# A change to a kernel

A Trainium2 kernel in Tile for eight cores. Each change is traced through the code before it is run; then its result is given, and at the end why.

## The inputs

From the reference program:

~~~python
D_MODEL = 1024
BATCH = 1
SEQ = 1024
DEPTH = 1
GDN_HEADS = 4
GDN_DK = 128
GDN_DV = 128
CONV_WIDTH = 4
GLA_HEADS = 4
GLA_DK = 128
GLA_DV = 256
GLA_GATE_RANK = 16
GLA_TAU = 16.0
CHUNK = 64
D_FF = 4 * D_MODEL
EPS = 1e-6
GDN_QK = GDN_HEADS * GDN_DK
GDN_V = GDN_HEADS * GDN_DV
GLA_QK = GLA_HEADS * GLA_DK
GLA_V = GLA_HEADS * GLA_DV
IN_SPLITS = (GDN_QK, GDN_QK, GDN_V, GDN_V, GDN_HEADS, GDN_HEADS,
             GLA_QK, GLA_QK, GLA_V, GLA_V, GLA_GATE_RANK,
             D_MODEL, D_MODEL)
IN_COLS = sum(IN_SPLITS)
kernel_name = 'hybrid_gdn_gla_sqrelu_sandwich'
_drawn_inputs = setup_float32
def setup_float32(seed: int = 0) -> dict:
    key = jax.random.key(0)
    ks = jax.random.split(key, 20)
    f32 = jnp.float32
    L, D = DEPTH, D_MODEL
    def normal(k, shape, scale):
        return jax.random.normal(k, shape, f32) * scale
    def gain(k, shape):
        return 1.0 + 0.02 * jax.random.normal(k, shape, f32)
    x = jax.random.normal(ks[0], (BATCH, SEQ, D), f32)
    w_in = normal(ks[1], (L, D, IN_COLS), D ** -0.5)
    conv_w = normal(ks[2], (L, CONV_WIDTH, 2 * GDN_QK + GDN_V), CONV_WIDTH ** -0.5)
    a_log = jnp.log(jax.random.uniform(ks[3], (L, GDN_HEADS), f32, 1.0, 16.0))
    dt = jnp.exp(jax.random.uniform(ks[4], (L, GDN_HEADS), f32, np.log(1e-3), np.log(1e-1)))
    dt_bias = dt + jnp.log(-jnp.expm1(-dt))
    gdn_norm = gain(ks[5], (L, GDN_DV))
    gla_gate_w2 = normal(ks[6], (L, GLA_GATE_RANK, GLA_QK), GLA_GATE_RANK ** -0.5)
    gla_gate_b = normal(ks[7], (L, GLA_QK), 0.01)
    gla_norm = gain(ks[8], (L, GLA_DV))
    w_out_a = normal(ks[9], (L, GDN_V, D), GDN_V ** -0.5)
    w_out_b = normal(ks[10], (L, GLA_V, D), GLA_V ** -0.5)
    w_o = normal(ks[11], (L, D, D), D ** -0.5)
    norm_mix_pre = gain(ks[12], (L, D))
    norm_mix_post = gain(ks[13], (L, D))
    norm_mlp_pre = gain(ks[14], (L, D))
    norm_mlp_post = gain(ks[15], (L, D))
    w_mlp_up = normal(ks[16], (L, D, D_FF), D ** -0.5)
    w_mlp_down = normal(ks[17], (L, D_FF, D), D_FF ** -0.5)
    return {'x': x, 'w_in': w_in, 'conv_w': conv_w, 'a_log': a_log, 'dt_bias': dt_bias,
            'gdn_norm': gdn_norm, 'gla_gate_w2': gla_gate_w2, 'gla_gate_b': gla_gate_b,
            'gla_norm': gla_norm, 'w_out_a': w_out_a, 'w_out_b': w_out_b, 'w_o': w_o,
            'norm_mix_pre': norm_mix_pre, 'norm_mix_post': norm_mix_post,
            'norm_mlp_pre': norm_mlp_pre, 'norm_mlp_post': norm_mlp_post,
            'w_mlp_up': w_mlp_up, 'w_mlp_down': w_mlp_down}
def setup_float32(seed=0):
    import zlib
    import numpy as np
    out = dict(_drawn_inputs(seed))
    spreads = {}
    factors = {'gdn_norm': 17.31,
     'gla_gate_b': 8.0,
     'gla_norm': 20.397,
     'norm_mix_post': 3.685,
     'norm_mlp_pre': 13.608,
     'norm_mlp_post': 17.882}
    for name, (base, spread) in spreads.items():
        noise = np.random.default_rng([zlib.crc32(name.encode()), seed]).standard_normal(out[name].shape)
        drawn = base * np.exp(spread * noise) if base else spread * noise
        out[name] = __import__('jax').numpy.asarray(drawn.astype(out[name].dtype))
    for name, factor in factors.items():
        out[name] = (out[name] * factor).astype(out[name].dtype)
    return out
def setup_inputs():
    return {k: jnp.asarray(v).astype(jnp.bfloat16) for k, v in setup_float32(0).items()}
~~~

## The kernel

This version passes the check below. Parts that the changes do not touch are left out, as marked.

~~~python
import numpy as np
import ml_dtypes
from concourse import bass, mybir
from concourse.libnrt import PhysicalAddress, logical_to_physical_core_id
BF = mybir.dt.bfloat16
F32 = mybir.dt.float32
ALU = mybir.AluOpType
ACT = mybir.ActivationFunctionType
P = 128
NEG = -1.0e30
EPS = 1e-6
G4 = ("core_b", "hbm")
def input_shard_spec():
    return {
        "w_mlp_up": (None, None, G4),
        "w_mlp_down": (None, G4, None),
        "gla_gate_w2": (None, None, G4),
        "gla_gate_b": (None, G4),
        "a_log": (None, G4),
        "dt_bias": (None, G4),
    }
def bf16_constants():
    p = np.arange(P)[:, None]
    f = np.arange(P)[None, :]
    blocks = {}
    blocks["ident"] = (p == f) * 1.0
# ... lines 27 to 40 left out
def tail_constants():
    p = np.arange(P)[:, None]
    f = np.arange(P)[None, :]
    x = np.arange(132)[None, :] - 3
    sel = ((x % 4 == 0) & (x // 4 == p % 32)) * 1.0
    return (p // 4 == f // 4).astype(np.float32), sel.astype(ml_dtypes.bfloat16)
def row_constants():
    z, o = np.zeros(P), np.ones(P)
    both = np.stack([o, o])
    dec = np.stack([z, o])
    eye = np.eye(2)
    sgn = np.array([[1.0], [-1.0]])
    reset = (np.arange(512) % P != 0) * 1.0
    mask = np.stack([np.zeros(512), reset])
    return np.concatenate([both, dec, eye, sgn], axis=1).astype(np.float32), mask.astype(ml_dtypes.bfloat16)
def kernel(tc, ins, outs):
# ... lines 57 to 60 left out
    V, S, T, GP, SY = nc.vector, nc.scalar, nc.tensor, nc.gpsimd, nc.sync
# ... lines 62 to 70 left out
    NOSYNC = mybir.DependencyInfo(mybir.DependencyClass.NoSync, mybir.DependencyReason.DATA)
    with tc.sbuf_pool(name="sb", bufs=1) as pool, tc.psum_pool(name="ps", bufs=1) as pp:
        def sb(shape, dt, name, **k):
            return pool.tile(shape, dt, name=name, **k)
        def mm_ps(name, shape=(P, 512), dt=F32):
            return pp.tile(list(shape), dt, name=name, tag="mm", bufs=3)
        def gd_ps(name, shape=(P, 512), dt=F32):
            return pp.tile(list(shape), dt, name=name, tag="gd", bufs=5)
        table = {"load": None, "ops": []}
        def act_phase(set_name):
            p = S.preload_act_table_set(set_name)
            for o in table["ops"]:
                tc.add_manual_dep(p.ins, o, NOSYNC, reason="act table")
            table["load"], table["ops"] = p.ins, []
        def A(out, in_, func, **k):
            i = S.activation(out, in_, func, **k)
            tc.add_manual_dep(i.ins, table["load"].name, NOSYNC, reason="act table")
            table["ops"].append(i.ins.name)
            return i
        def rsqrt_act(out, in_, scale, eps_t, bias=0.0, tmp=None):
            A(tmp, in_, ACT.Ln, bias=eps_t, scale=scale)
            A(out, tmp, ACT.Exp, scale=-0.5, bias=bias)
        LNEXP, SILU = "natural_log_exp_and_others", "silu_and_others"
# ... lines 94 to 101 left out
        r_out = [sb([P, 8, 256], BF, f"r_out{t}") for t in range(4)]
# ... lines 103 to 105 left out
        with cctx as cc:
# ... lines 107 to 110 left out
            def arms():
                for arm in tc.SwitchCoreId([mybir.EngineType.Pool], n=128):
                    me = arm.logical % 8
                    base = arm.logical - me
                    def dst(ap, r, sem):
                        pa = PhysicalAddress.from_phys(
                            logical_to_physical_core_id(base + r, arm.node_id_4, trn_type="TRN2"))
                        return bass.Dst(ap, rid=pa.rid, pnc=pa.pnc, write_sem=sem.sem)
                    yield me, dst
            def scatter4(tile, whole, src, slot):
                sem = sem_of[id(tile)]
                for me, dst in arms():
                    g0, m = me // 4 * 4, me % 4
                    cc.remote_dma_fused([bass.RemoteDMATransfer(
                        dma_engine_mask=0xF << (4 * j), srcs=[src(m, j)],
                        dsts=[dst(slot(m), g0 + j, sem)], alu_op=bass.HOSTGEN_ALU_COPY) for j in range(4)], local_sem=sent)
                posted.append((16, whole))
                cc.wait_inc(sem, 16, acquire=[tile[:]])
            cb = sb([P, carr.shape[1]], BF, "cb")
            cr = sb([2, rarr.shape[1]], F32, "cr")
            def C(n, w=P):
                return cb[:, coff[n]:coff[n] + w]
# ... lines 133 to 197 left out
            def to_f32(src, shape, name):
                t = sb(shape, F32, name)
                GP.tensor_copy(t[:], src)
                return t
# ... lines 202 to 208 left out
            def keep_warm(n, name):
                pw = mm_ps(name)
                for i in range(n):
                    T.matmul(pw[:], zw[:, 0:P], zw[:], start=True, stop=True)
            with tc.manual_schedule(engines={eng.PE, eng.DVE, eng.Activation}):
# ... lines 214 to 218 left out
                def rs(t):
                    rsqrt_act(rsx[:, t:t + 1], ssx[:, t:t + 1], 1.0 / 1024, eps_t, tmp=tmpx[:, t:t + 1])
                def sqv(t):
                    V.scalar_tensor_tensor(ht[t][:], xt[t][:], 1.0, xt[t][:], op0=ALU.mult, op1=ALU.mult, accum_out=ssx[:, t:t + 1])
                def sqa(t):
                    S.activation(ht[t][:], xt[t][:], ACT.Square, accum_out=ssx[:, t:t + 1])
                tps = [gd_ps(f"tp{i}", (P, 2, 512), BF) for i in range(4)]
                def norm(t):
                    V.tensor_scalar(ht[t][:], xt[t][:], rsx[:, t:t + 1], None, op0=ALU.mult)
                    for k in range(8):
                        T.transpose(tps[k // 2][:, k % 2, t * P:(t + 1) * P], ht[t][:, k * P:(k + 1) * P], ident)
# ... lines 230 to 243 left out
                for k in range(8):
                    if k not in (3, 5, 7):
                        V.tensor_scalar(hT[:, k, :], tps[k // 2][:, k % 2, :], wpre_f[:, k:k + 1], None, op0=ALU.mult)
                    else:
                        S.activation(hT[:, k, :], tps[k // 2][:, k % 2, :], ACT.Copy, scale=wpre_f[:, k:k + 1])
# ... lines 249 to 256 left out
                def proj_mm(ps, w, lo, ks, width=P):
                    for k in ks:
                        T.matmul(ps[0:width, :], w[:, k, lo:lo + width], hT[:, k, :], start=(k == 0), stop=(k == 7))
# ... lines 260 to 267 left out
                V.tensor_scalar(rows[0][:], pjs[0:2, :], rc[:, 1:2], r_sgn, op0=ALU.add, op1=ALU.mult)
                V.tensor_scalar(rsx[0:3, 4:5], rsx[0:3, 4:5], flag[0:3, :], None, op0=ALU.mult)
                V.tensor_scalar(hh[:], xh[:], rsx[0:3, 4:5], None, op0=ALU.mult)
                ps1 = mm_ps("pj1")
                proj_mm(ps1, wa[1], 0, range(4))
# ... lines 273 to 286 left out
                def halo(s, ph):
                    for k in range(8):
                        T.matmul(ph[:, 0:3], wa[s][:, k, :], hTh[:, k, :], start=(k == 0), stop=(k == 7))
                    V.tensor_copy(raw[s][:, 0:3], ph[:, 0:3])
                def conv(s, pc, taps=range(4)):
                    for jj in taps:
                        T.matmul(pc[:], dg[:, s * 4 + jj, :], raw[s][:, jj:jj + 512], start=(jj == 0), stop=(jj == 3))
# ... lines 294 to 296 left out
                V.scalar_tensor_tensor(rows[2][:], rows[0][:], 0.0, rows[1][:], op0=ALU.min, op1=ALU.subtract)
                V.tensor_scalar(rows[2][:], rows[2][:], ea[:], None, op0=ALU.mult)
                R = rows[0]
                V.tensor_tensor_scan(R[:], r_mask[0:2, :], rows[2][:], 0.0, op0=ALU.mult, op1=ALU.add)
# ... lines 301 to 308 left out
                sg = sb([P, 512], BF, "sg")
                def sigmoid(i, pc, out=None):
                    if i == 0:
                        A(tf[:], pc[:], ACT.Exp, scale=-1.0)
                    elif i == 1:
                        A(tf[:], tf[:], ACT.Ln, bias=one_t)
                    else:
                        A(out[:], tf[:], ACT.Exp, scale=-1.0)
# ... lines 317 to 329 left out
                gcol = colv[:, 0:8].rearrange("p (c a) -> p c a", a=2)[:, :, 1]
                def dec_mm(pd, sel_, mask, part):
                    if part == 0:
                        T.matmul(pd[:].rearrange("p c t -> p (c t)"), sel_, R[:], start=True, stop=False)
                    else:
                        T.matmul(pd[:], ident, C(mask).unsqueeze(1).broadcast_to((P, 4, P)), start=False, stop=True)
                def dec_sub(i, pd):
                    d = sb([P, 4, P], F32, "dtmp", tag=["vk", "xh"][i])
                    V.tensor_tensor(d[:], pd[:], gcol.unsqueeze(2).broadcast_to((P, 4, P)), op=ALU.subtract)
                    return d
# ... lines 340 to 357 left out
                D = [sb([P, 4, P], BF, f"D{i}") for i in range(2)]
                A(D[0][:], dt0[:], ACT.Exp)
                kq = sb([P, 4, 2, P], BF, "kq")
                aq = sb([P, 4, 2, P], BF, "aq")
                ch4 = lambda t: t[:].rearrange("p (c t) -> p c t", c=4)
                V.tensor_tensor(kq[:, :, 0, :], ch4(qkv[1]), ch4(rn), op=ALU.mult)
                def attn_mm(i, pk):
                    for c in range(4):
                        T.matmul(pk[:, c, :], kq[:, c, 0, :], kq[:, c, i, :], start=True, stop=True)
# ... lines 367 to 375 left out
                for l in range(7):
                    (V if l < 2 else GP).tensor_tensor(cn[:, l, :, :], aq[:, :, 0, :], C(f"lev{l}").unsqueeze(1).broadcast_to((P, 4, P)), op=ALU.mult)
                    if l == 0:
                        XT = sb([P, 4, P], BF, "XT", bufs=2)
# ... lines 380 to 388 left out
                pdc = sb([P, 8], F32, "pdc")
                fl = lambda t: t[:].rearrange("p c t -> p (c t)")
                gk = sb([P, 8, 64], BF, "gk", tag="gk")
                gq = sb([P, 8, 64], BF, "gq")
# ... lines 393 to 403 left out
                H = {}
                def fillers():
# ... lines 406 to 432 left out
                    def pv_mm(pv, t2, t, ks):
                        for k in ks:
                            T.matmul(pv[:, t, :], hT[:, k, (2 * t2 + t) * P:(2 * t2 + t + 1) * P], wv[:, k, :], start=(k == 0), stop=(k == 7))
# ... lines 436 to 490 left out
                    yield
                    sprev = None
                    for c in range(8):
                        h0 = 64 * (c % 2)
# ... lines 495 to 546 left out
                def fill(n=1):
                    for _ in range(n):
                        next(gen, None)
                fill(2)
                pX = gd_ps("pX", (P, 4, P))
# ... lines 552 to 554 left out
                X = sb([P, 4, P], BF, "X", bufs=2)
                hs = [slice(0, 2), slice(2, 4)]
                def evac2(s, out, in_):
                    if s == 0:
                        V.tensor_copy(out, in_)
                    else:
                        S.activation(out, in_, ACT.Copy)
# ... lines 562 to 564 left out
                for l in range(1, 7):
                    M = sb([P, 4, P], BF, "M", bufs=2)
# ... lines 567 to 574 left out
                    fill(1)
                    Xn = sb([P, 4, P], BF, "X", bufs=2) if l < 6 else None
                    XTn = sb([P, 4, P], BF, "XT", bufs=2)
                    def upd(old, lhs, rhs, new, name):
                        pxs = []
                        for s in range(2):
                            px = gd_ps(name, (P, 2, P))
                            if s == 1:
                                T.matmul(px[:], ident, old[:, hs[s], :], start=True, stop=False)
                            for c in range(2):
                                T.matmul(px[:, c, :], lhs[:, 2 * s + c, :], rhs[:, 2 * s + c, :], start=(s == 0), stop=(s == 0 or c == 1))
                            pxs.append(px)
                        V.tensor_tensor(new[:, hs[0], :], pxs[0][:], old[:, hs[0], :], op=ALU.add)
                        S.activation(new[:, hs[1], :], pxs[1][:], ACT.Copy)
# ... lines 589 to 593 left out
                    X, XT = Xn, XTn
                vk = H["vk"]
                uw = sb([P, 4, 2, P], BF, "uw2")
                MT = sb([P, 4, P], BF, "MT", tag="D0")
# ... lines 598 to 615 left out
                Z = sb([P, 4, 2, P], BF, "Z", tag="dg")
                GP.memset(Z[:, 0, 0, :], 0.0)
                GP.tensor_copy(Z[:, 0, 1, :], ident)
                for c in range(4):
# ... lines 620 to 626 left out
                    else:
                        V.tensor_copy(st[:, 0:P], pz[:, 0, :])
                while "state" not in H:
                    fill(1)
                sem = sem_of[id(r_st)]
# ... lines 632 to 642 left out
                def zr_mm(i, ks):
                    w_, lo = ((wr, 0), (wr, P), (wa[3], 0))[i]
                    if i not in pzr:
                        pzr[i] = mm_ps(f"pjr{i}")
                    proj_mm(pzr[i], w_, lo, ks)
                def zr_out(i):
                    gi = (1, 2, 0)[i]
                    A(zr[i][:], pzr[i][:], ACT.Silu)
                    V.tensor_scalar(zr[i][:], zr[i][:], gnw_f[:, gi:gi + 1], None, op0=ALU.mult)
                qd = sb([P, 4, P], BF, "qd")
                GP.tensor_tensor(qd[:], kq[:, :, 1, :], H["egr"][:], op=ALU.mult)
# ... lines 654 to 668 left out
                V.copy_predicated(at[:], C("gmask").bitcast(mybir.dt.uint16).unsqueeze(1).broadcast_to((P, 4, P)), pat[:])
                pg = gd_ps("pg", (P, 3, P))
                for c in range(1, 4):
                    T.matmul(pg[:, c - 1, :], Z[:, c, 1, :], qe[:, c, :], start=True, stop=True)
                S.activation(qg[:, 1:4, :], pg[:], ACT.Copy)
                zr_mm(1, range(4, 8))
                zr_out(1)
                po = gd_ps("po")
                for c in range(4):
                    T.matmul(po[:, c * P:(c + 1) * P], uw[:, c, 0, :], aq[:, c, 1, :], start=(c == 0), stop=False)
                    if c > 0:
                        T.matmul(po[:, c * P:(c + 1) * P], Z[:, c, 0, :], qe[:, c, :], start=False, stop=False)
                pob = [gd_ps("pob0"), gd_ps("pob1")]
                for e in range(2):
                    for t in range(4):
                        o = pob[e][:, t * P:(t + 1) * P]
                        T.matmul(o, vt[:, t, e * P:(e + 1) * P], at[:, t, :], start=(t == 0), stop=False)
                        for c in (2 * t, 2 * t + 1):
                            if c > 0:
                                T.matmul(pob[e][:, c * 64:(c + 1) * 64], sbf[:, c - 1, e * P:(e + 1) * P], qde[:, c, :], start=False, stop=False)
                zr_mm(2, range(8))
                zr_out(2)
                act_phase(LNEXP)
                V.tensor_scalar(sin[:], r_st[:], flag[:], None, op0=ALU.mult)
                for e in range(2):
                    for t in range(4):
                        T.matmul(pob[e][:, t * P:(t + 1) * P], sin[:, P + e * P:P + (e + 1) * P], fl(qgl)[:, t * P:(t + 1) * P], start=False, stop=(t == 3))
                for c in range(4):
                    T.matmul(po[:, c * P:(c + 1) * P], sin[:, 0:P], qg[:, c, :], start=False, stop=(c == 3))
                hTo = sb([P, 8, 4, 32], BF, "hTo", tag="b")
                GP.tensor_copy(hTo[:], hT[:].rearrange("p k (t f) -> p k t f", t=4)[:, :, :, bass.ds(head * 32, 32)])
                tg = sb([P, 4, 512], BF, "tg")
                pgs = {}
                def gate_mm(i, ks):
                    if i not in pgs:
                        pgs[i] = mm_ps(f"pjg{i}")
                    for k in ks:
                        T.matmul(pgs[i][:], hTo[:, k, :, :].rearrange("p t f -> p (t f)"), wg[i][:, k, :], start=(k == 0), stop=(k == 7))
                ya = sb([P, 4, 4, 32], BF, "ya", tag="kdt")
                yb = sb([P, 4, 2, 4, 32], BF, "yb", tag="ax")
                psb, psa = gd_ps("psob"), gd_ps("psoa")
                sqs, gz = [], []
                for i, p_ in enumerate((*pob, po)):
                    sq_ = sb([P, 512], BF, "sq2", tag=["rn", "rn", "sgq2"][i], bufs=[2, 2, 1][i])
                    S.activation(sq_[:], p_[:], ACT.Square)
                    g = sb([P, 512], BF, "gz", tag=["gk", "gq", "qd"][i])
                    V.tensor_tensor(g[:], p_[:], zr[i][:], op=ALU.mult)
                    sqs.append(sq_)
                    gz.append(g)
                gate_mm(2, range(4))
                T.matmul(psb[:], ones, sqs[0][:], start=True, stop=False)
                T.matmul(psb[:], ones, sqs[1][:], start=False, stop=True)
                gate_mm(2, range(4, 6))
                T.matmul(psa[:], ones, sqs[2][:], start=True, stop=True)
                rb = sb([P, 512], BF, "rb", tag="sg")
                ra = sb([P, 512], BF, "ra", tag="M", bufs=2)
                rsqrt_act(rb[:], psb[:], 1.0 / 256, eps_t, tmp=tf[:])
                tfa = sb([P, 512], F32, "tfa", tag="kq")
                rsqrt_act(ra[:], psa[:], 1.0 / 128, eps_t, tmp=tfa[:])
                perm = lambda t: t[:].rearrange("p (t j f) -> p t j f", t=4, j=4)
                for e in range(2):
                    V.tensor_tensor(yb[:, :, e, :, :].rearrange("p j t f -> p t j f"), perm(gz[e]), perm(rb), op=ALU.mult)
                scatter4(r_yb, yb[:], lambda m, j: yb[:, j, :, :, :].rearrange("p e t f -> p (e t f)"),
                         lambda m: r_yb[:, m, :, :].rearrange("p e t -> p (e t)"))
                V.tensor_tensor(ya[:].rearrange("p j t f -> p t j f"), perm(gz[2]), perm(ra), op=ALU.mult)
                scatter4(r_ya, ya[:], lambda m, j: ya[:, j, :, :].rearrange("p t f -> p (t f)"), lambda m: r_ya[:, m, :])
                gate_mm(2, range(6, 8))
                act_phase(SILU)
                for i in (0, 3, 1):
                    gate_mm(i, range(8))
                for i in (2, 0, 3, 1):
                    A(tg[:, i, :], pgs[i][:], ACT.Tanh, scale=0.5)
                act_phase(LNEXP)
                wo = []
                wor = ins["w_o"][0].rearrange("(k p) n -> p k n", p=P)
                for i in range(2):
                    t = sb([P, 4, 1024], BF, f"wo{i}", tag=f"wg{i}")
                    SY.dma_start(out=t[:], in_=wor[:, 4 * i:4 * i + 4, :])
                    wo += [t[:, k, :] for k in range(4)]
                wup = []
                for tag, n in (("cn", 3), ("wa2", 1), ("wa3", 1), ("xg", 1), ("vk", 1), ("kq", 1)):
                    t = sb([P, n, 1024], BF, f"wup_{tag}", tag=tag)
                    SY.dma_start(out=t[:], in_=ins["w_mlp_up"][0].rearrange("(k p) n -> p k n", p=P)[:, len(wup):len(wup) + n, :])
                    wup += [t[:, k, :] for k in range(n)]
                wd = []
                wdr = ins["w_mlp_down"][0].rearrange("(k p) n -> p k n", p=P)
                for i, (tag, n) in enumerate((("wa0", 1), ("wa1", 1), ("wk", 1), ("wq", 1), ("wv", 2), ("wr", 2))):
                    t = sb([P, n, 1024], BF, f"wd{i}", tag=tag)
                    SY.dma_start(out=t[:], in_=wdr[:, len(wd):len(wd) + n, :])
                    wd += [t[:, k, :] for k in range(n)]
                xown, wpost = [], []
                for n in range(2):
                    t = sb([P, 512], BF, f"xown{n}", tag=["egr", "at"][n])
                    for q in range(4):
                        SY.dma_start(out=t[32 * q:32 * q + 32, :], in_=xd[bass.ds(half * 512 + head * 32 + q * 128, 32), n * 512:(n + 1) * 512])
                    xown.append(t)
                for n in range(2):
                    t = sb([P, 512], BF, f"wpost{n}", tag=["ex0", "wg3"][n])
                    SY.dma_start(out=t[:], in_=ins["norm_mix_post"][0:1, n * 512:(n + 1) * 512].broadcast_to((P, 512)))
                    wpost.append(t)
                wpq = sb([P, 256], BF, "wpq", tag="ex2")
                for q in range(4):
                    SY.dma_start(out=wpq[bass.ds(q, 32, step=4), :], in_=ins["norm_mlp_post"][0:1, q * 256:(q + 1) * 256].broadcast_to((32, 256)))
                grp = sb([P, P], F32, "grp", tag="ex3")
                SY.dma_start(out=grp[:], in_=cg_dram[:, :])
                sel4 = sb([P, 132], BF, "sel4", tag="ex1")
                SY.dma_start(out=sel4[:], in_=cs_dram[:, :])
                mgT = sb([P, 8, P], BF, "mgT", tag="dg")
                s8 = sb([P, 12], F32, "s8")
                x2 = sb([P, 1024], F32, "x2", tag="sbf")
                h2 = sb([P, 1024], BF, "h2", tag="vt")
                hc = [slice(0, 512), slice(512, 1024)]
                pmo = [gd_ps("pmo0"), gd_ps("pmo1")]
                mg = [sb([P, 512], BF, f"mg{n}", tag=f"D{n}") for n in range(2)]
                def merge_b(n):
                    pb_ = mm_ps("pb_")
                    for i in range(8):
                        T.matmul(pb_[:], r_yb[:, i // 2, i % 2, :], wob[i][:, n * 512:(n + 1) * 512], start=(i == 0), stop=(i == 7))
                    m2 = sb([P, 512], BF, "m2", tag=["raw2", "qkv2"][n])
                    V.scalar_tensor_tensor(m2[:], tg[:, 2 + n, :], 1.0, pb_[:], op0=ALU.add, op1=ALU.mult)
                    return m2
                def merge_a(n, m2):
                    pa_ = mm_ps("pa_")
                    for i in range(4):
                        T.matmul(pa_[:], r_ya[:, i, :], woa[:, i, n * 512:(n + 1) * 512], start=(i == 0), stop=(i == 3))
                    m1 = sb([P, 512], BF, "m1", tag=f"raw{n}")
                    V.scalar_tensor_tensor(m1[:], tg[:, n, :], 1.0, pa_[:], op0=ALU.add, op1=ALU.mult)
                    V.tensor_tensor(mg[n][:], m1[:], m2[:], op=ALU.add)
                def flip(n):
                    pt = gd_ps("ptm", (P, 4, P), BF)
                    for k in range(4):
                        T.transpose(pt[:, k, :], mg[n][:, k * P:(k + 1) * P], ident)
                    S.activation(mgT[:, 4 * n:4 * n + 4, :], pt[:], ACT.Copy)
                def wo_mm(ks, ns):
                    for k in ks:
                        for n in ns:
                            T.matmul(pmo[n][:], mgT[:, k, :], wo[k][:, n * 512:(n + 1) * 512], start=(k == 0), stop=(k == 7))
                m2 = merge_b(0)
                merge_a(0, m2)
                m2 = merge_b(1)
                flip(0)
                merge_a(1, m2)
                wo_mm(range(4), (0, 1))
                flip(1)
                wo_mm(range(4, 8), (0,))
                wo_mm(range(4, 8), (1,))
                keep_warm(8, "warm1")
                for n in range(2):
                    S.activation(h2[:, hc[n]], pmo[n][:], ACT.Square, scale=0.5, accum_out=s8[:, n:n + 1])
                    V.tensor_tensor(x2[:, hc[n]], pmo[n][:], wpost[n][:], op=ALU.mult)
                V.tensor_tensor(s8[:, 2:3], s8[:, 0:1], s8[:, 1:2], op=ALU.add)
                rsqrt_act(s8[:, 4:5], s8[:, 2:3], 1.0 / 1024, eps_t, bias=lnh_t, tmp=s8[:, 3:4])
                h2T = [sb([P, 4, P], BF, f"h2T{n}", tag=f"qkv{n}") for n in range(2)]
                pts = []
                for n in range(2):
                    V.scalar_tensor_tensor(h2[:, hc[n]], x2[:, hc[n]], s8[:, 4:5], xown[n][:], op0=ALU.mult, op1=ALU.add)
                    pt = gd_ps("pth", (P, 4, P), BF)
                    for k in range(4):
                        T.transpose(pt[:, k, :], h2[:, (4 * n + k) * P:(4 * n + k + 1) * P], ident)
                    pts.append(pt)
                for n in range(2):
                    V.tensor_tensor(h2T[n][:], pts[n][:], pre[:, 1, 4 * n:4 * n + 4].unsqueeze(2).broadcast_to((P, 4, P)), op=ALU.mult)
                    sem = sem_of[id(r_h2[n])]
                    for me, dst in arms():
                        g0, m = me // 4 * 4, me % 4
                        cc.remote_dma_fused([bass.RemoteDMATransfer(
                            dma_engine_mask=0xFFFF, srcs=[h2T[n][:]],
                            dsts=[dst(r_h2[n][:, (m - j - 1) % 4, :, :], g0 + j, sem) for j in range(4) if j != m],
                            alu_op=bass.HOSTGEN_ALU_COPY)], local_sem=sent)
                    posted.append((16, h2T[n][:]))
                    cc.wait_inc(sem, 48, acquire=[r_h2[n][:]])
                x2d = nc.dram_tensor("x2d", [P, 1024], F32)
                x2q = sb([P, 4, 256], F32, "x2q", tag="wg2")
                for n in range(2):
                    V.scalar_tensor_tensor(x2[:, hc[n]], x2[:, hc[n]], s8[:, 4:5], xown[n][:], op0=ALU.mult, op1=ALU.add)
                SY.dma_start(out=x2d[:, :], in_=x2[:])
                SY.dma_start(out=x2q[:], in_=x2d[:, :].flatten().rearrange("(t p c) -> p t c", t=4, c=256))
                fin = sb([P, 16], F32, "fin", tag="sc")
                fs, rsf, epsq, ssx2 = (fin[:, 4 * i:4 * i + 4] for i in range(4))
            uT = sb([P, 8, 4, 4, 32], BF, "uT", tag="hT")
            ob = sb([P, 4, 256], BF, "ob", tag="b")
            gf = sb([P, 4, 256], F32, "gf", tag="tg")
            ov = outs[0][0].flatten().rearrange("(h t j p c) -> t h p j c", h=2, t=4, j=4, p=P)
            def finish_mm(t):
                pf = gd_ps("pf", (P, 256))
                for q in range(4):
                    T.matmul(pf[:], sel4[:, 3 - q:131 - q], r_rs[t][q], start=(q == 0), stop=(q == 3))
                S.activation(ob[:, t, :], pf[:], ACT.Square, accum_out=fs[:, t:t + 1])
                V.tensor_tensor(gf[:, t, :], pf[:], wpq[:], op=ALU.mult)
            def finish_tile(t):
                ps = gd_ps("pfs", (P, 1))
                T.matmul(ps[:], grp[:], fs[:, t:t + 1], start=True, stop=True)
                rsqrt_act(rsf[:, t:t + 1], ps[:], 1.0 / 1024, epsq[:, t:t + 1], tmp=rsf[:, t:t + 1])
                V.scalar_tensor_tensor(ob[:, t, :], gf[:, t, :], rsf[:, t:t + 1], x2q[:, t, :], op0=ALU.mult, op1=ALU.add)
            def share_tile(t):
                inc = cc.remote_dma_broadcast_einops(r_out[t][:], ob[:, t, :], remote_sem=sem_out[t], repeat="R p f -> S p R f", local_sem=sent)
                posted.append((nc.gpsimd.remote_dma_broadcast_local_sem_inc, ob[:, t, :]))
                cc.wait_inc(sem_out[t], inc, acquire=[r_out[t][:]])
                for h in range(2):
                    SY.dma_start(out=ov[t][h], in_=r_out[t][:, 4 * h:4 * h + 4, :])
            def down(t, n, part, mid=None):
                pdn = mm_ps("pdn")
                for f in range(8):
                    if f == 5 and mid is not None:
                        mid()
                    T.matmul(pdn[:], uT[:, f, t, :, :].rearrange("p s f -> p (s f)"), wd[f][:, n * 512:(n + 1) * 512], start=(f == 0), stop=(f == 7))
                if (t, n) == (3, 1):
                    V.tensor_copy(part[:, 512:736], pdn[:, 0:224])
                    S.activation(part[:, 736:1024], pdn[:, 224:512], ACT.Copy)
                elif n == 0:
                    V.tensor_copy(part[:, hc[n]], pdn[:])
                else:
                    S.activation(part[:, hc[n]], pdn[:], ACT.Copy)
            def send_part(t, part, cols, tile, own_cols):
                def piece(m, j):
                    s = (j - m - 1) % 4
                    return part[32 * s:32 * s + 32, cols]
                scatter4(tile, part[:, cols], piece, lambda m: tile[32 * m:32 * m + 32, own_cols])
            with tc.manual_schedule(engines={eng.PE, eng.DVE, eng.Activation, eng.Pool}):
                for f4 in range(2):
                    pu = gd_ps(f"puo{f4}", (P, 4, P))
                    for f in range(4):
                        fo = (4 * f4 + f) * P
                        for k in range(8):
                            T.matmul(pu[:, f, :], wup[k][:, fo:fo + P], h2T[k // 4][:, k % 4, :], start=(k == 0), stop=(k == 7))
                    rl = sb([P, 4, P], BF, "rlo", tag="X", bufs=2)
                    S.activation(rl[:], pu[:], ACT.Relu)
                    rv = rl[:].rearrange("p k (t f) -> p k t f", t=4)
                    V.tensor_tensor(uT[:, 4 * f4:4 * f4 + 4, :, 3, :], rv, rv, op=ALU.mult)
                for f in range(8):
                    pu = mm_ps("pur", (P, 3, P))
                    for k in range(8):
                        T.matmul(pu[:], wup[k][:, f * P:(f + 1) * P], r_h2[k // 4][:, :, k % 4, :], start=(k == 0), stop=(k == 7))
                    rl = sb([P, 3, P], BF, "rl", tag="M", bufs=2)
                    S.activation(rl[:], pu[:], ACT.Relu)
                    rv = rl[:].rearrange("p s (t f) -> p s t f", t=4)
                    V.tensor_tensor(uT[:, f, :, 0:3, :].rearrange("p t s f -> p s t f"), rv, rv, op=ALU.mult)
                    if 2 <= f < 6:
                        S.activation(ob[:, f - 2, :], x2q[:, f - 2, :], ACT.Square, accum_out=ssx2[:, f - 2:f - 1])
                    elif f == 6:
                        pe_ = gd_ps("peps", (P, 4))
                        T.matmul(pe_[:], grp[:], ssx2, start=True, stop=True)
                        V.tensor_scalar(rsf, pe_[:], 1.0 / 1024, EPS, op0=ALU.mult, op1=ALU.add)
                        V.tensor_tensor(epsq, rsf, rsf, op=ALU.mult)
                        V.tensor_scalar(epsq, epsq, EPS, None, op0=ALU.mult)
                mids = {(1, 1): lambda: finish_mm(0), (2, 0): lambda: finish_tile(0), (2, 1): lambda: finish_mm(1),
                        (3, 0): lambda: finish_tile(1), (3, 1): lambda: finish_mm(2)}
                for t in range(4):
                    part = sb([P, 1024], BF, "part", tag=f"x{t}")
                    for n in range(2):
                        down(t, n, part, mids.get((t, n)))
                        if n == 0 and t >= 2:
                            share_tile(t - 2)
                        if t == 3:
                            send_part(t, part, hc[n], r_rs3[n], slice(0, 512))
                    if t < 3:
                        send_part(t, part, slice(0, 1024), r_rsw[t], slice(0, 1024))
                finish_tile(2)
                share_tile(2)
                finish_mm(3)
                finish_tile(3)
                share_tile(3)
                cc.wait_inc(sent, sum(n for n, _ in posted), acquire_for_writing=[a for _, a in posted], block_collective=True)
~~~

## The check

Each version is built for the chip and then run in the instruction-level simulator with its race detector on. The run must end, and the outputs must be finite and agree with the reference within bounds. A version can fail by a data race, a semaphore race, a deadlock, NaN or inf, wrong values, a read of memory that it has not written, or a refusal by the build. The simulator fills memory that was never written with NaN and refuses most reads of bytes that still belong to an earlier tile. Tile gives a tile its slot at its first write; tiles of one tag take their slots in the order in which the code first writes them, while other ready work may be reordered; a deadlock over slots is found when the kernel is built. The race detector takes semaphore waits and drains, with what follows from them, as order. Queue order serves between TensorE's matmuls and transposes, except in the row-tile case below; on another engine it does not order a compute instruction's write after an earlier compute instruction's read, whatever the distance. It also counts as data races, when nothing orders them, two engines on one PSUM bank and 32-partition quadrant, reads included; two matmuls from different row tiles of one tiling mode into one bank and quadrant; and two Pool instructions in which different Q7 cores both read or both write the same 16 partitions, the cores being counted from each operand's start partition. A wait on an engine's compute instruction covers its earlier compute instructions. Most reads of SBUF or PSUM bytes last written under another tensor's name are refused, padding included.

## Change 1, to the kernel above

~~~diff
--- before.py
+++ after.py
@@ -866,11 +866,11 @@
                 cc.wait_inc(sem_out[t], inc, acquire=[r_out[t][:]])
                 for h in range(2):
                     SY.dma_start(out=ov[t][h], in_=r_out[t][:, 4 * h:4 * h + 4, :])
-            def down(t, n, part, mid=None):
+            def down(t, n, part, mids):
                 pdn = mm_ps("pdn")
                 for f in range(8):
-                    if f == 5 and mid is not None:
-                        mid()
+                    if (t, n, f) in mids:
+                        mids[t, n, f]()
                     T.matmul(pdn[:], uT[:, f, t, :, :].rearrange("p s f -> p (s f)"), wd[f][:, n * 512:(n + 1) * 512], start=(f == 0), stop=(f == 7))
                 if (t, n) == (3, 1):
                     V.tensor_copy(part[:, 512:736], pdn[:, 0:224])
@@ -911,20 +911,20 @@
                         V.tensor_scalar(rsf, pe_[:], 1.0 / 1024, EPS, op0=ALU.mult, op1=ALU.add)
                         V.tensor_tensor(epsq, rsf, rsf, op=ALU.mult)
                         V.tensor_scalar(epsq, epsq, EPS, None, op0=ALU.mult)
-                mids = {(1, 1): lambda: finish_mm(0), (2, 0): lambda: finish_tile(0), (2, 1): lambda: finish_mm(1),
-                        (3, 0): lambda: finish_tile(1), (3, 1): lambda: finish_mm(2)}
+                mids = {(1, 1, 4): lambda: finish_mm(0), (2, 0, 2): lambda: finish_tile(0), (2, 1, 4): lambda: finish_mm(1),
+                        (3, 0, 1): lambda: finish_tile(1), (3, 1, 2): lambda: finish_mm(2), (3, 1, 6): lambda: finish_tile(2)}
                 for t in range(4):
                     part = sb([P, 1024], BF, "part", tag=f"x{t}")
                     for n in range(2):
-                        down(t, n, part, mids.get((t, n)))
-                        if n == 0 and t >= 2:
-                            share_tile(t - 2)
+                        down(t, n, part, mids)
+                        if t == 3:
+                            share_tile(n + 1)
                         if t == 3:
                             send_part(t, part, hc[n], r_rs3[n], slice(0, 512))
+                        if (t, n) == (2, 0):
+                            share_tile(0)
                     if t < 3:
                         send_part(t, part, slice(0, 1024), r_rsw[t], slice(0, 1024))
-                finish_tile(2)
-                share_tile(2)
                 finish_mm(3)
                 finish_tile(3)
                 share_tile(3)
~~~

### Trace

1. The diff, hunk by hunk.
 - `def down(t, n, part, mids)`: the single callback at f == 5 becomes a lookup of `(t, n, f)`. PSUM tag "mm" (`pdn`) stays open around it, and the callbacks use tag "gd".
 - The `mids` table gets three-part keys. `finish_mm(0)`, `finish_tile(0)`, `finish_mm(1)`, `finish_tile(1)` and `finish_mm(2)` move within the same `down` calls. `finish_tile(2)` is new in `down(3, 1)` at f = 6. Touched: `pf`, `pfs`, `fs`, `rsf`, `gf`, `ob`.
 - The loop: `share_tile(0)` after `down(2,0)`, `share_tile(1)` after `down(3,0)`, `share_tile(2)` after `down(3,1)` but before the last `send_part`. Touched: `sem_out[2]`, `r_out[2]`, `sent`, `posted`.
 - The trailing `finish_tile(2)` and `share_tile(2)` are removed.

2. Is every callback called exactly once, and is the Python sound? `down(t, n, part, mids)` is called for t = 0..3, n = 0..1, with f running over 0..7. The keys are (1,1,4), (2,0,2), (2,1,4), (3,0,1), (3,1,2) and (3,1,6); each f is below 8, so each fires once. `mids[t, n, f]` is the same tuple as the test. For t = 0 no key matches. `finish_mm(3)` and `finish_tile(3)` remain after the loop. Six callbacks plus those two cover `finish_mm` and `finish_tile` for 0..3.

3. Are the shares complete and ordered after their data?
 - t = 2, n = 0: `if t == 3` is false, then `(t, n) == (2, 0)` runs `share_tile(0)`. `finish_tile(0)` ran at f = 2 of that same `down`, so the write of `ob[:, 0, :]` is traced first.
 - t = 2, n = 1: no share, then `send_part(2, ...)`.
 - t = 3, n = 0: `share_tile(1)`, with `finish_tile(1)` traced at f = 1 of this `down`; then `send_part` into `r_rs3[0]`.
 - t = 3, n = 1: `share_tile(2)`, with `finish_tile(2)` traced at f = 6; then `send_part` into `r_rs3[1]`.
 - The end: `share_tile(3)`.
 Shares 0 and 1 stand where they stood; only share 2 moves, ahead of one scatter. Reads of `ob[:, t, :]` follow its `scalar_tensor_tensor` in trace order, so Tile records the dependency.

4. Can a `start=True` inside an open `pdn` group clear its bits? `finish_mm` writes `gd_ps("pf", (P, 256))` and `finish_tile` writes `gd_ps("pfs", (P, 1))`, while `pdn` is tag "mm". The Trainium skill's page on PSUM says that a first matmul clears bits over its own 2 KiB bank and only there, and each PSUM tile is padded to a bank. `pdn` is [128, 512] fp32, a whole bank. After f = 0..5 of `down(3,1)`, the `pfs` matmul leaves `pdn`'s bits set and f = 6 accumulates. The sum is kept.

5. PSUM slots. The "gd" tiles in first-write order on the tail are puo0, puo1, peps, pf0, pfs0, pf1, pfs1, pf2, pfs2, pf3, pfs3, five slots. `pfs2` needs one among those held before: pf0, pfs0, pf1, pfs1 and pf2 are the five before it, so it needs at worst the release of pf0. Its readers, the Square and the `gf` multiply of `finish_mm(0)`, were traced in `down(1,1)`, far earlier on ACT and DVE. For "mm", `pdn` of (3,1) replaces that of (2,0), whose reader `V.tensor_copy(part[:, hc[n]], pdn[:])` is also earlier. The order of "gd" first writes is the same as before, since pf2, pfs2, pf3 already ran in that order.

6. Does a wait cycle form among PE, ACT and DVE, which are kept in code order? Run `down(3,1)`:
 - PE: f = 0, 1; four pf2 matmuls (need `r_rs[2]`); f = 2..5; the pfs2 matmul (needs `fs[:, 2:3]`); f = 6, 7.
 - ACT: Square of pf2 with `accum_out=fs[:, 2:3]`, Ln and Exp on `rsf[:, 2:3]`, then the copy of pdn columns 224..511.
 - DVE: `gf[:, 2, :]`, the `scalar_tensor_tensor` into `ob[:, 2, :]`, then the copy of pdn columns 0..223.
 pfs2 waits on ACT's Square, which waits only on pf2. Ln waits on pfs2. DVE's `ob` write waits on Exp. The pdn copies come after and wait on f = 7. All arrows point backwards in the code. The four matmuls f = 2..5 are merely the gap that may hide the Square. The same holds for `finish_tile(1)` at f = 1 of (3,0): its `fs[:, 1:2]` was produced by `finish_mm(1)` in (2,1).

7. Does Pool, also in code order, lock up across cores? Assume the worst: every `cc.wait_inc` blocks Pool. The sequence is send 0, send 1, share 0, send 2, share 1, send 3a, share 2, send 3b, share 3. Share 2 needs `finish_tile(2)`, hence `r_rsw[2]`, hence the peers' send 2, which every core issues earlier. It waits on `sem_out[2]` for the other cores' share 2, which stand at the same place and need send 2 and the PE work. PE in `down(3,1)` needs nothing from send 3b. Send 3b then needs `part[:, 512:1024]`, ready after `down(3,1)`. `finish_mm(3)` needs 3a and 3b, both issued before it. Each wait rests only on earlier sends, so no cycle is found even then.

8. Are semaphores met by the wrong increment? `share_tile(2)` uses `sem_out[2]` alone and takes its own `inc`; the scatter uses `sem_of[id(tile)]`, a different one per tile as printed by the lookup. Their creation is left out. `sent` is waited on once, with `sum(n for n, _ in posted)`; the swap of share 2 and send 3b permutes the list without changing the sum. Both entries stay in `acquire_for_writing`.

9. Data in flight. While share 2's DMA reads `ob[:, 2, :]`, later writes to `ob` are those of `finish_mm(3)` and `finish_tile(3)`, on `ob[:, 3, :]`. Share 1's source is `ob[:, 1, :]`, and `finish_mm(2)`'s Square writes `ob[:, 2, :]`. Disjoint. Send 3a reads `part[:, 0:512]` while the (3,1) copies write 512..1023: disjoint. Is `r_out[2]` on a peer ready for an earlier remote write? It is its own `[P, 8, 256]` tile under a name of its own per t, read only by the two stores of tile 2, and no later writer exists. Share 0 already lands without any r_rs3 exchange before it, and the printed code gives no other user of `r_out[2]`.

10. `fin` columns: `fs`, `rsf` and `epsq` were laid down before. `epsq[:, 2:3]` comes from f == 6 of the up-projection, prior to the loop. `finish_tile(2)` overwrites only `rsf[:, 2:3]`. The addend `x2q[:, 2, :]` was loaded long before. Ln and Exp stay under the LNEXP table; Copy and Square are used there as before. Operands keep their engines: `grp` and `fs` are SBUF fp32, `ps` is PSUM.

11. Weighing. No fault was found. The riskiest new access is the pfs2 matmul inside the open `pdn` group, closed by `gd_ps("pfs", (P, 1))`, a different bank; next is Pool's share 2 ahead of the last scatter, closed by `send_part(t, part, slice(0, 1024), r_rsw[t], ...)` standing before it on every core. The creation of `r_rsw`, `r_rs3` and the semaphores is left out, which leaves some doubt. The forecast is that the version passes, with the same values as before.

Verdict before the run: it passes the check (chance of passing: 91 in 100).

### Result

The version passed the check.

## Why change 1 passed

A near version failed with a data race:

~~~text
concourse.bass_interp.WorkerRaceCondition: Worker process crashed during simulation: 4 (exit code 1), 5 (exit code 1), 6 (exit code 1), 7 (exit code 1), 8 (exit code 1)
Worker 4 raised bass_rust.RaceCondition: Single-core race (core 3)
WRITE(ob_1900) without proper synchronization with prior op READ(ob_1900) that updates collective_14_88 to 152, but this WRITE only waited on collective_14_88 >= 0. The prior op reads the source of core 3's remote-DMA group 10: 1 of 8 directions arrived; core 3 semaphore 112: arrival value 6, this WRITE is ordered after 0 (semaphore values counted in increments since the start of the program).
[cut]
~~~

From that version to this one:

~~~diff
--- before.py
+++ after.py
@@ -918,6 +918,6 @@
                     for n in range(2):
                         down(t, n, part, mids)
-                        if (t, n) == (3, 1):
-                            share_tile(2)
+                        if t == 3:
+                            share_tile(n + 1)
                         if t == 3:
                             send_part(t, part, hc[n], r_rs3[n], slice(0, 512))
@@ -926,6 +926,4 @@
                     if t < 3:
                         send_part(t, part, slice(0, 1024), r_rsw[t], slice(0, 1024))
-                    if t == 2:
-                        share_tile(1)
                 finish_mm(3)
                 finish_tile(3)
~~~

The place most easily broken is the order of `share_tile(t)` and `finish_tile(t)`. The share's remote DMA reads `ob[:, t, :]`, and the code makes no later write to `ob` wait for it. `cc.wait_inc(sem_out[t], inc, acquire=[r_out[t][:]])` covers only the receive tile, and the entry in `posted` is acquired for writing only by the last `cc.wait_inc(sent, ...)`. So the last write of each slice must precede its share. Here `finish_tile(1)` runs at key `(3, 0, 1)`, inside `down(3, 0)`, and `finish_tile(2)` at `(3, 1, 6)`. `share_tile(n + 1)` under `if t == 3` follows each of those calls. Later writes go to other slices.

The near version has the same `mids` but ran `share_tile(1)` under `if t == 2`, after the n loop and so before `down(3, 0)`. The DMA then read slice 1 holding only the Square scratch of `finish_mm(1)`, and `finish_tile(1)` wrote that slice with no wait. The message says this of `ob_1900`: a WRITE ordered after 0 against a remote-DMA read with 1 of 8 directions arrived. It does not name the slice or the instructions, but the differing lines move only `share_tile(1)`, and in the near version the only write to slice 1 after it is that of `finish_tile(1)`, so these two are the pair. The rule comes from the settled facts on waits and the message.

On a chip. No chip run of this version is shown, and a pass in the simulator leaves that open.

The trace in hindsight. The forecast was right. Step 3 decided it, placing each share after its `finish_tile`; step 9 closed the reverse hazard by showing the later writes to `ob` fall in other slices. Step 7 rested on a supposition, "every `cc.wait_inc` blocks Pool"; by default it holds no engine. Step 8 rested partly on the left-out creation of the semaphores. The pass settles the doubt about `r_rsw`, `r_rs3` and the semaphores for the simulator. Step 11 ranked the pfs2 matmul first, while the near version's run shows the share's order to be the tighter risk.

To carry over. When callbacks or shares move in a pipelined loop, check that the last write of each slice is issued before the remote DMA that reads it, since `wait_inc` on the receive tile does not protect the source.
